# A change to a kernel

A Trainium2 kernel in raw Bass. Each change is traced through the code before it is run; then its result is given, and at the end why.

## The inputs

From the reference program:

~~~python
D_MODEL = 1024
BATCH = 1
SEQ = 256
DEPTH = 2
N_HEADS = 16
HEAD_DIM = D_MODEL // N_HEADS
N_KV_GROUPS = 4
HEADS_PER_GROUP = N_HEADS // N_KV_GROUPS
N_BRANCH = 3
CMP_LEN = 32
CMP_STRIDE = 16
CMP_HIDDEN = 4 * HEAD_DIM
SLC_LEN = 64
SLC_TOP_N = 16
WINDOW = 512
Q_BLOCK = 64
D_FF = 2816
CONV_WIDTH = 3
RMS_EPS = 1e-6
NEG_INF = -1e30
FORCE_SCORE = 1e30
GRID_W = 64
CTX_LEN = 256
N_MIXERS = 3
Q_BLOCK_2 = 128
ROPE_BASE = 10000.0
NORM_EPS = 1e-6
DIFF_DH = 64
DIFF_HEADS = D_MODEL // (2 * DIFF_DH)
GQA_DH = 128
GQA_HEADS = D_MODEL // GQA_DH
GQA_KV_HEADS = max(GQA_HEADS // 4, 1)
GQA_GROUP = GQA_HEADS // GQA_KV_HEADS
GLA_HEADS = 4
GLA_DK = D_MODEL // 2
GLA_DV = D_MODEL
GLA_DK_H = GLA_DK // GLA_HEADS
GLA_DV_H = GLA_DV // GLA_HEADS
GLA_GATE_RANK = 16
GLA_TAU = 16.0
GLA_CHUNK = 64
FFN_HIDDEN = ((8 * D_MODEL // 3 + 255) // 256) * 256
N_A = len(range(0, DEPTH, N_MIXERS))
N_B = len(range(1, DEPTH, N_MIXERS))
N_C = len(range(2, DEPTH, N_MIXERS))
def setup_inputs(seed=0):
    out = dict(first_inputs(seed))
    for name, value in second_inputs(seed + 1).items():
        if name != "x":
            out[name + "_2"] = value
    return out
def setup_inputs(seed=0):
    import zlib
    import numpy as np
    out = dict(_drawn_inputs(seed))
    spreads = {}
    factors = {'ada_b': 2.814,
     'kv_norm_g': 3.07,
     'kv_ada_b': 8.0,
     'cmp_pos': 3.199,
     'ada_b_2': 5.0,
     'norm1_g_2': 8.0,
     'norm2_g_2': 8.0,
     'diff_q_norm_2': 8.0,
     'diff_k_norm_2': 8.0,
     'diff_lambda_q1_2': 64.0,
     'diff_lambda_k1_2': 64.0,
     'diff_lambda_q2_2': 8.0,
     'diff_lambda_k2_2': 8.0,
     'diff_subln_2': 8.0,
     'gqa_q_norm_2': 8.0,
     'gqa_k_norm_2': 8.0}
    for name, (base, spread) in spreads.items():
        noise = np.random.default_rng([zlib.crc32(name.encode()), seed]).standard_normal(out[name].shape)
        drawn = base * np.exp(spread * noise) if base else spread * noise
        out[name] = jnp.asarray(drawn.astype(out[name].dtype))
    for name, factor in factors.items():
        out[name] = (out[name] * factor).astype(out[name].dtype)
    return out
~~~

## The kernel

This version passes the check below. Parts that the changes do not touch are left out, as marked.

~~~python
from contextlib import ExitStack, contextmanager
import concourse.bass as bass
import numpy as np
from concourse import mybir
F32 = mybir.dt.float32
F32R = mybir.dt.float32r
ALU = mybir.AluOpType
ACT = mybir.ActivationFunctionType
AX_X = mybir.AxisListType.X
P = 128
D = 1024
KC = D // P
SEQ = 256
FF = 2816
FC = FF // P
UNIT = 2048
WCOL = UNIT // KC
RING = 3
ADA_RING = 2
EPS = 1e-6
DH = 64
# ... lines 22 to 27 left out
MASKED = -1e30
GELU_SCALE = (2.0 / np.pi) ** 0.5
GRID_W = 64
# ... lines 31 to 36 stand in the diff
        self.marks = {}
        self.now = {}
    def done(self, ins, sem, label=None, by=1):
        ins.then_inc(sem, by)
        self.now[sem.name] = self.now.get(sem.name, 0) + by
        if label is not None:
            assert label not in self.marks, label
            self.marks[label] = self.now[sem.name]
    def at(self, label):
        return 1 if self.known is None else self.known[label]
def trace(nc, t, io, out, stop):
    ctx = ExitStack()
    with ctx:
        def sb(name, shape, dt=F32):
            return ctx.enter_context(nc.sbuf_tensor(name, shape, dt))
        def sem(name):
            return ctx.enter_context(nc.semaphore(name))
        stage = sb("stage", [P, RING, UNIT])
        w_hi = sb("w_hi", [P, RING, UNIT], F32R)
        w_lo = sb("w_lo", [P, RING, UNIT], F32R)
        ada = sb("ada", [P, ADA_RING, UNIT])
        xs = sb("xs", [P, 4, D])
        h_hi = sb("h_hi", [P, KC * 512], F32R)
        h_lo = sb("h_lo", [P, KC * 512], F32R)
# ... lines 61 to 66 left out
        cols = sb("cols", [P, 512])
        modv = sb("modv", [P, 32, 16])
        modc = sb("modc", [P, 3, 16])
        ada_row = sb("ada_row", [P, 512])
        sel = sb("sel", [P, 4])
        cond = sb("cond", [P, 2, KC, 32])
        stat = sb("stat", [P, 32])
        w2 = sb("w2", [P, 4, DH])
# ... lines 75 to 79 left out
        w_landed = [sem(f"w_landed{i}") for i in range(RING)]
        ada_landed = [sem(f"ada_landed{i}") for i in range(ADA_RING)]
        hi_done = sem("hi_done")
        lo_done = sem("lo_done")
        w_used = sem("w_used")
        ada_used = sem("ada_used")
        ada_rowed = sem("ada_rowed")
        ada_sum = sem("ada_sum")
        ada_col = sem("ada_col")
        part_done = [sem(f"part_done{i}") for i in range(3)]
        silu_done = sem("silu_done")
        mid_done = sem("mid_done")
        mhi_done = sem("mhi_done")
# ... lines 93 to 98 stand in the diff
        dve_s = sem("dve_s")
        act_s = sem("act_s")
        pool_s = sem("pool_s")
        stored = sem("stored")
        class Sub:
            pass
        col_at = {}
        pieces = []
        ncol = 0
        for name in ("ada_b", "kv_ada_b", "ada_b_2", "norm_g", "kv_norm_g", "norm1_g_2", "norm2_g_2",
                     "a_conv", "c", "c_2", "c_ctx_2", "cmp_pos", "diff_subln_2"):
            n = int(np.prod(io[name].shape)) // P
            flat = io[name]
# ... lines 112 to 121 left out
                flat = flat.rearrange("a b c (r q) -> (a b c r) q", q=P)
            col_at[name] = ncol
            pieces.append((ncol, n, flat))
# ... lines 125 to 131 stand in the diff
            if v < 11:
                return col_at["kv_ada_b"] + (v - 9) * KC
            if v < 20:
                return col_at["ada_b"] + (v - 2) * KC
            return col_at["ada_b_2"] + (v - 20) * KC
        def ada_src(v):
            if v < 9:
                return io["ada_w"][0], v
            if v < 11:
                return io["kv_ada_w"], v - 9
            if v < 20:
                return io["ada_w"][1], v - 11
            return io["ada_w_2"][(v - 20) // 6], (v - 20) % 6
# ... lines 145 to 151 stand in the diff
                     ks=[3, 4, 5, 6, 7, 0, 1, 2] if kind == "diff" else list(range(KC)), w_in=w_in, w_out=w_out, T=T, v=N["vec"], nvec=nvec, v0=v0, u=N["unit"], c=N["chunk"],
                     b=N["bstep"], sc=N["silu"], sb=list(N["step"]), g_pre=g_pre, g_post=g_post, weight=weight,
                     post=g_post is not None, units=steps * parts, bsteps=bsteps)
            N["unit"] += steps * parts + bsteps
            N["vec"] += nvec
            N["chunk"] += 2 * steps if kind in ("ffn", "conv") else 0
            N["bstep"] += bsteps
            if kind == "ffn":
                N["silu"] += 2 * steps
            for q in range(parts if kind in ("ffn", "conv") else 0):
                N["step"][q] += steps
            subs.append(s)
        subs = []
        half, one = 0.5, 1.0
        add("ffn", io["ffn_w_in"][0, 0], io["ffn_w_out"][0, 0], 256, 5, 0, norm_col(0, 0, 0), norm_col(0, 0, 1), half, 11, 2, 11)
        add("conv", io["a_w_in"][0], io["a_w_out"][0], 256, 4, 3, norm_col(0, 1, 0), norm_col(0, 1, 1), one, 4, 3, 4)
        add("ffn", io["ffn_w_in"][0, 1], io["ffn_w_out"][0, 1], 256, 5, 6, norm_col(0, 2, 0), norm_col(0, 2, 1), half, 11, 2, 11)
        add("kv", io["kv_w"], None, 256, 0, 9, col_at["kv_norm_g"], None, one, 6, 1, 0)
        add("ffn", io["ffn_w_in"][1, 0], io["ffn_w_out"][1, 0], 256, 5, 11, norm_col(1, 0, 0), norm_col(1, 0, 1), half, 11, 2, 11)
        add("nsa", io["b_w_in"][0], io["b_w_out"][0], 256, 0, 14, norm_col(1, 1, 0), norm_col(1, 1, 1), one, 5, 1, 4)
        add("ffn", io["ffn_w_in"][1, 1], io["ffn_w_out"][1, 1], 256, 5, 17, norm_col(1, 2, 0), norm_col(1, 2, 1), half, 11, 2, 11)
# ... lines 173 to 179 stand in the diff
            while prev >= 0 and (not subs[prev]["bsteps"] or tt >= subs[prev]["Td"] // P):
                prev -= 1
            return None if prev < 0 else (f"s{prev}", "x", tt, 1)
        n_units = subs[-1]["u"] + subs[-1]["units"] + subs[-1]["bsteps"]
# ... lines 184 to 187 left out
        def for_b(eng, s, f):
            if s["bsteps"] == FC // 2:
                for j in range(RING):
                    f(j, None)
                with eng.Fori(1, 3) as i:
                    for j in range(RING):
                        f(j, i)
                for j in range(3 * RING, s["bsteps"]):
                    f(j, None)
            else:
                for j in range(s["bsteps"]):
# ... lines 199 to 204 stand in the diff
        flat_gate = gate_b[:, :, :].rearrange("p c d -> p (c d)")
        flat_diag = diag[:, :, :].rearrange("p h d -> p (h d)")
        flat_ada = ada[:, :, :].rearrange("p s n -> p (s n)")
        flat_astat = astat[:, :, :, :].rearrange("p b k r -> p (b k r)")
        class Wide:
            def __init__(w, s):
                w.diff = s["kind"] == "diff"
                w.dh = 64 if w.diff else 128
                w.hh = WCOL // w.dh
                w.rope = io["rope64"] if w.diff else io["rope128"]
# ... lines 215 to 230 left out
            def nat(w, n):
                return mid[:, 8192 + n % 2 * D:8192 + n % 2 * D + w.tiles(n) * WCOL]
# ... lines 233 to 281 left out
        def h_at(buf, s, k, tt, n=1):
# ... lines 283 to 293 left out
        at = [KEEP]
# ... lines 295 to 312 left out
        qT = mid[:, 2048:4096].rearrange("p (c t) -> p c t", c=KC)
# ... lines 314 to 320 left out
        def _(sp):
            def load_unit(u, src, k, i=None, per=0, n=None):
                s = u % RING
                if u >= RING or i is not None:
                    sp.wait_ge(lo_done, u - RING + 1 + (0 if i is None else i * per))
                dst = stage[:, s, 0:k * (n or UNIT // k)].rearrange("p (k n) -> p k n", k=k)
                sp.dma_start(dst, src).then_inc(w_landed[s], 16)
            def load_vec(v, src, j, half, i=None):
# ... lines 329 to 335 stand in the diff
                    c0 = j * D if i is None else i * D + j * D
                    a = src[q * 2 * P:(q + 1) * 2 * P, bass.ds(c0, D)].rearrange("(k p) n -> p k n", p=P)
                    sp.dma_start(ada[:, s, :].rearrange("p (k n) -> p k n", k=2), a).then_inc(ada_landed[s], 16)
            def col_unit(w, c0):
                return w[:, bass.ds(c0, WCOL)].rearrange("(k p) n -> p k n", p=P)
# ... lines 341 to 343 left out
            for at, rows, flat in pieces:
                done = 0
                while done < rows:
                    k = min(rows - done, P - (at + done) % P)
                    r = (at + done) % P
                    c = (at + done) // P * P
                    sp.dma_start(diag[r:r + k, 0, c:c + P], flat[done:done + k, :]).then_inc(rows_landed, 16)
# ... lines 351 to 365 stand in the diff
            cmp_late = []
            late = []
            def single_vec(v):
                for w in late:
                    load_vec(w, *ada_src(w), 1)
                late.clear()
                if v is not None:
                    load_vec(v, *ada_src(v), 0)
                    late.append(v)
            def load_tables(s):
                w = Wide(s)
                prev = subs[s["n"] - 1]
                sp.wait_ge(pe_s, t.at((f"s{prev['n']}", "gate", prev["Td"] // 256 - 1, 1)))
                for k in range(2):
                    sp.dma_start(flat_diag[:, k * 256:k * 256 + 2 * w.dh].rearrange("p (t d) -> p t d", t=2),
                                 w.rope[k].rearrange("(t p) d -> p t d", p=P)).then_inc(tables_landed, 16)
                for k in range(2):
                    src = io[w.norms[k]][0].partition_broadcast(P).unsqueeze(1).broadcast_to([P, w.hh, w.dh])
                    sp.dma_start(flat_diag[:, 512 + k * 256:768 + k * 256].rearrange("p (h d) -> p h d", d=w.dh),
                                 src).then_inc(tables_landed, 16)
                if w.diff:
                    for k, name in enumerate(("q1", "k1", "q2", "k2")):
                        sp.dma_start(lam_in[:, k, :], io[f"diff_lambda_{name}_2"][0].partition_broadcast(P)).then_inc(lam_landed, 16)
            def b_units(s, u):
                def one_unit(j, i):
                    r0 = j * 2 * P if i is None else i * (RING * 2 * P) + j * 2 * P
                    load_unit(u + j, row_unit(s["w_out"], r0), 2, i, RING)
                    if j == 1 and i is None:
                        single_vec(None)
                for_b(sp, s, one_unit)
            for s in subs:
                u = s["u"]
                if s["kind"] == "ffn":
                    src, j0 = ada_src(s["v"]) if s["nvec"] else (None, 0)
                    def block3(k0, i):
# ... lines 401 to 420 stand in the diff
                            u += 1
                        single_vec(s["v"] + k)
                    b_units(s, u)
                elif s["kind"] in ("kv", "nsa", "diff", "gqa"):
                    if s["kind"] in ("diff", "gqa"):
                        load_tables(s)
                    for k in range(s["units"]):
                        if s["kind"] == "nsa" and k == 4:
                            load_unit(u + k, s["w_in"][:, D:D + 48].rearrange("(k p) n -> p k n", p=P), KC, n=48)
                        else:
                            load_unit(u + k, col_unit(s["w_in"], k * WCOL), KC)
                    if s["kind"] == "kv":
# ... lines 433 to 436 left out
            for tt in range(2):
                sp.wait_ge(dve_s, t.at(x_mark(len(subs), tt)))
                sp.dma_start(out[0, tt * P:(tt + 1) * P, :], xs[:, tt, :]).then_inc(stored, 16)
            sp.wait_ge(stored, 32)
# ... lines 441 to 497 left out
        def _(act):
            a = nc.scalar
            def split(n, i=None, per=0):
                if i is None and n >= n_units:
                    return
                s = n % RING
                k = 0 if i is None else i * per
                act.wait_ge(w_landed[s], 16 * (n // RING + 1) + (0 if i is None else i * (16 * per // RING)))
                if n >= RING or i is not None:
                    act.wait_ge(w_used, n - RING + 1 + k)
                a.copy(w_hi[:, s, :], stage[:, s, :]).then_inc(hi_done, 1)
            def mid_split(s, j, i=None, first=False):
                T = s["Td"]
                o = s["slots"]
                slot = j % RING
                c = 2 * j * T if i is None else i * (2 * RING * T) + 2 * j * T
                k = 0 if i is None else i * RING
# ... lines 515 to 517 left out
                elif j >= RING or i is not None:
                    act.wait_ge(w_used, u - RING + 1 + k)
# ... lines 520 to 525 left out
                elif s["kind"] not in ("ffn", "conv"):
                    act.wait_ge(act_s, t.at((f"s{s['n']}", "o")))
                elif i is None:
                    act.wait_ge(mid_done, s["c"] + (2 * j + 2 if j < RING else 2 * s["bsteps"]))
# ... lines 530 to 540 left out
                t.done(a.activation(st(0, tt, 3), st(0, tt, 1), ACT.Sqrt, scale=1.0 / D, bias=st(0, tt, 2)), act_s, (tag, "root", tt))
            def x_norm(prev, s, tt):
# ... lines 543 to 549 stand in the diff
                for h in range(2):
                    if mark is not None:
                        act.wait_ge(dve_s, t.at((mark[0], "x", tt, h)))
                    t.done(a.activation(junk(h), xs[:, tt, h * 512:(h + 1) * 512], ACT.Square, accum_out=st(1, tt, h)),
                           act_s, (tag, "xss", tt, h))
                act.wait_ge(dve_s, t.at((tag, "xmean0", tt)))
                act.wait_ge(act_s, t.at((tag, "xss", tt, 1)))
                t.done(a.activation(st(1, tt, 3), st(1, tt, 1), ACT.Sqrt, scale=1.0 / D, bias=st(1, tt, 2)), act_s, (tag, "xroot", tt))
                act.wait_ge(dve_s, t.at((tag, "rstd", tt)))
                t.done(a.activation(xn(tt)[:, 512:1024], xs[:, tt, 512:1024], ACT.Copy, scale=st(1, tt, 4)), act_s, (tag, "xnb", tt))
# ... lines 560 to 568 left out
            def first_half(prev, s):
                for tt in (2, 3):
                    x_norm(prev, s, tt)
                for k in s["ks"][0:5]:
                    hi_pair(s, k, 1)
            def boundary(prev, s):
# ... lines 575 to 579 left out
                nu = s["u"]
                if n_prev:
                    split(nu)
# ... lines 583 to 588 stand in the diff
                for tt in range(n_prev):
                    y_stats(prev, tt)
                    if tt == n_prev - 1 and s["T"] == 512:
                        act.wait_ge(w_used, nu)
                        for k in s["ks"][5:] if early_half(s) else s["ks"][0:2]:
                            hi_pair(s, k, s["cs"][0])
                    x_norm(prev, s, tt)
# ... lines 596 to 605 left out
                if n_prev:
                    split(nu + 1)
# ... lines 608 to 683 left out
            def wide_act(s, tag):
# ... lines 685 to 688 left out
                for n in range(s["units"] + 1):
                    if n < s["units"]:
                        split(u + n + AHEAD)
                        nt = w.tiles(n)
                        halves = (1, 0) if w.diff and n == 0 else range(nt // 2)
                        for half in halves:
# ... lines 695 to 700 left out
                            else:
                                c0 = (n - w.nk) * WCOL
                                dst = w.v[:, 2 * half:2 * half + 2, c0:c0 + WCOL]
                                b = b.rearrange("p (k c) -> p k c", k=2)
                            t.done(a.copy(dst, b), act_s, (tag, "ev", n, half))
                        if n < w.nk:
# ... lines 707 to 709 left out
                            t.done(a.activation(w.sq[:, 0:nt * WCOL], w.nat(n), ACT.Square), act_s, (tag, "sq", n))
# ... lines 711 to 714 left out
                    if 0 <= i < w.nk:
                        act.wait_ge(pe_s, t.at((tag, "ut", i)))
# ... lines 717 to 723 stand in the diff
                    diff_act(s, tag, w)
                else:
# ... lines 726 to 783 left out
            act.wait_ge(dve_s, t.at("cols"))
            act.wait_ge(pool_s, t.at("ones"))
# ... lines 786 to 795 stand in the diff
                    boundary(subs[si - 1] if si else None, s)
                if s["kind"] == "ffn":
                    table(ACT.Silu)
                u, c = s["u"], s["c"]
                T = s["T"]
                if s["kind"] == "ffn":
                    def step(j, i=None):
                        per = 6
                        split(u + 2 * j + 2, i, per)
# ... lines 805 to 813 left out
                        split(u + 2 * j + 3, i, per)
                    for_steps(act, s, lambda j0, i: [step(j, i) for j in range(3)])
                    step(9)
                    if T == 256:
                        mid_split(s, 0)
                    step(10)
                elif s["kind"] == "conv":
                    for j in range(4):
                        for q in range(3):
                            split(u + 3 * j + q + 2)
                    mid_split(s, 0)
                elif s["kind"] == "kv":
# ... lines 826 to 845 left out
                nxt = subs[si + 1] if si + 1 < len(subs) else None
# ... lines 847 to 850 left out
        def _(dve):
            v = nc.vector
            def split(n, i=None, per=0):
                if i is None and n >= n_units:
                    return
                s = n % RING
                dve.wait_ge(hi_done, n + 1 + (0 if i is None else i * per))
                v.tensor_tensor(w_lo[:, s, :], stage[:, s, :], w_hi[:, s, :].bitcast(F32), ALU.subtract).then_inc(lo_done, 1)
            def mid_split(s, j, i=None):
                T = s["Td"]
# ... lines 861 to 864 left out
                dve.wait_ge(mhi_done, s["b"] + j + 1 + (0 if i is None else i * RING))
                v.tensor_tensor(h_lo[:, r], mid[:, bass.ds(c, 2 * T)], h_hi[:, r].bitcast(F32), ALU.subtract).then_inc(mlo_done, 1)
            def vec_row(vi, i=None):
                dve.wait_ge(ada_used, (rv(vi) + 1) * VEC_UNITS + (0 if i is None else i * VEC_UNITS))
                v.tensor_copy(ada_row[:, :], bank[4][:, :]).then_inc(ada_rowed, 1)
            def vec_col(vi, i=None):
                dve.wait_ge(ada_sum, rv(vi) + 1 + (0 if i is None else i))
# ... lines 872 to 880 left out
                ins.then_inc(ada_col, 1)
            def mod_in(s, tag):
                dve.wait_ge(ada_col, rv(s["v0"] + 1) + 1)
                for st in range(s["T"] // 256):
                    g = cols[:, s["g_pre"]:s["g_pre"] + 8]
                    t.done(v.scalar_tensor_tensor(out=modc[:, s["A"], 8 * st:8 * st + 8], in0=modv[:, s["v0"] + 1, 8 * st:8 * st + 8],
                                                  scalar=1.0, in1=g, op0=ALU.add, op1=ALU.mult), dve_s, (tag, "A", st))
# ... lines 888 to 918 left out
            def x_norm(s, tt, meanwhile=()):
                tag = f"s{s['n']}"
                for f in meanwhile[0:1]:
                    f()
                mean(1, tt, (tag, "xss", tt, 0), (tag, "xmean0", tt))
                for f in meanwhile[1:]:
                    f()
                inverse(1, tt, (tag, "xroot", tt), (tag, "rstd", tt))
                t.done(v.tensor_scalar(xn(tt)[:, 0:512], xs[:, tt, 0:512], st(1, tt, 4), None, ALU.mult), dve_s, (tag, "xn", tt))
            def affine(s, k, tt, src_tag):
                tag = f"s{s['n']}"
                dve.wait_ge(pe_s, t.at((src_tag, "tr", tt, k // 4)))
                if s["A"]:
                    if tt:
                        dve.wait_ge(pool_s, t.at((tag, "lo", group_of(s, k, 0), 0)))
                    else:
                        dve.wait_ge(pool_s, t.at((src_tag, "lo", group_of(subs[s["n"] - 1], k, 0), 0)))
                        dve.wait_ge(pool_s, t.at((src_tag, "lo", group_of(subs[s["n"] - 1], k, 1), 1)))
                t.done(v.tensor_scalar(h32(s, k, tt), xt(s, tt, k), modc[:, s["A"], k:k + 1], modv[:, s["v0"], k:k + 1], ALU.mult, ALU.add),
                       dve_s, (tag, "h32", k, tt))
            def affine_pair(s, k, c):
# ... lines 940 to 944 left out
                t.done(v.tensor_scalar(h32_pair(k), xt_pair(c, k), modc[:, s["A"], 8 * c + k:8 * c + k + 1],
                                       modv[:, s["v0"], 8 * c + k:8 * c + k + 1], ALU.mult, ALU.add), dve_s, (tag, "h32", k, c))
            def first_half(s):
                mod_in(s, f"s{s['n']}")
                for tt in (2, 3):
                    x_norm(s, tt)
                for k in s["ks"]:
                    affine_pair(s, k, 1)
            def boundary(prev, s):
# ... lines 954 to 959 left out
                nu = s["u"]
                one = [lambda k=k, tt=tt: affine(s, k, tt, tag) for tt in range(2) for k in range(KC)]
                pair = [lambda k=k, c=c: affine_pair(s, k, c) for c in (s["cs"][1:] if early_half(s) else s["cs"]) for k in s["ks"]]
# ... lines 963 to 970 stand in the diff
                    y_update(prev, tt)
                    if s["T"] == 256:
                        x_norm(s, tt, one[0:4] if tt == 1 else ())
                    elif n_prev == 2:
                        x_norm(s, tt)
                    else:
                        x_norm(s, tt, pair[0:2] if tt == 2 else pair[2:4] if tt == 3 else ())
                if n_prev:
                    for f in one[4:] if s["T"] == 256 else pair if n_prev == 2 else pair[4:]:
                        f()
                    split(nu + 1)
            def gate(s, tag, st):
                if st == 0:
                    dve.wait_ge(ada_col, rv(s["v0"] + 2) + 1)
                gv = modv[:, s["v0"] + 2, 8 * st:8 * st + 8]
                if s["post"]:
                    t.done(v.scalar_tensor_tensor(out=modc[:, 2, 8 * st:8 * st + 8], in0=gv, scalar=s["weight"],
                                                  in1=cols[:, s["g_post"]:s["g_post"] + 8], op0=ALU.mult, op1=ALU.mult), dve_s, (tag, "G", st))
# ... lines 989 to 996 left out
            def kv_dve(s, tag):
                u = s["u"]
                for n in range(6):
                    split(u + n + AHEAD)
                    if n < 2 and s["n"] + 1 < len(subs):
                        for k in range(KC):
                            affine(subs[s["n"] + 1], k, n, tag)
# ... lines 1004 to 1011 left out
                for kv in range(2):
                    for c in range(16):
                        dve.wait_ge(dve_s, t.at((tag, "ev", kv, 1)))
                        src = kc2[:, kv, :, 2 * c:2 * c + CMP_STRIDE * (N_CMP - 1) + 1:CMP_STRIDE]
                        col = col_at["cmp_pos"] + kv * 16 + c
# ... lines 1017 to 1026 stand in the diff
                dve.wait_ge(dve_s, t.at((tag, "poly")))
                t.done(v.tensor_tensor(hx3, hx3, hx, ALU.mult), dve_s, (tag, "gin"))
                dve.wait_ge(act_s, t.at((tag, "tanh")))
                v.scalar_tensor_tensor(out=gT, in0=hx2, scalar=1.0, in1=hx, op0=ALU.add, op1=ALU.mult).then_inc(ada_col, 1)
            def nsa_dve(s, tag):
                u = s["u"]
                for n in range(5):
                    split(u + n + AHEAD)
                dve.wait_ge(pool_s, t.at(("distances", 1)))
                dve.wait_ge(act_s, t.at((tag, "gexp")))
                t.done(v.tensor_scalar(gsig[:, :, :], gsig[:, :, :], 1.0, None, ALU.add), dve_s, (tag, "g1"))
# ... lines 1038 to 1040 left out
                for J in range(len(jobs) + 1):
                    if J < len(jobs):
# ... lines 1043 to 1048 left out
                        for r in range(R):
                            slope = 2.0 ** (-8.0 * (g * R + r + 1) / HEADS)
                            sc = bank[2 * b + r % 2][:, r // 2 * 256:r // 2 * 256 + nk]
                            ins = v.scalar_tensor_tensor(out=probs[b][:, r, 0:nk], in0=d, scalar=slope, in1=sc, op0=ALU.mult, op1=ALU.add)
# ... lines 1053 to 1079 left out
            def wide_dve(s, tag):
# ... lines 1081 to 1083 left out
                dve.wait_ge(tables_landed, 64 if w.diff or subs[0]["kind"] == "gqa" else 128)
# ... lines 1085 to 1148 left out
            def diff_dve(s, tag, w):
# ... lines 1150 to 1179 left out
                t.done(v.tensor_scalar(ada_row[:, 32:64], ada_row[:, 0:32], 1.0 / P, EPS, ALU.mult, ALU.add), dve_s, (tag, "omean"))
# ... lines 1181 to 1202 left out
                        dve.wait_ge(dve_s, t.at((tag, "inv", i)))
                        t.done(v.tensor_scalar(probs_g[b], probs_g[b], astat[:, b, 3, 0:1], None, ALU.mult), dve_s, (tag, "p", i))
# ... lines 1205 to 1215 stand in the diff
                    if not early_half(s):
                        mod_in(s, tag)
                    if s["kind"] == "kv" and si + 1 < len(subs):
                        mod_in(subs[si + 1], f"s{si + 1}")
                    boundary(subs[si - 1] if si else None, s)
                u, c, T = s["u"], s["c"], s["T"]
                if s["kind"] == "ffn":
                    def step(j, i=None):
                        split(u + 2 * j + 2, i, 6)
                        split(u + 2 * j + 3, i, 6)
# ... lines 1226 to 1232 left out
                            o = (2 * j + q) * T if i is None else i * (6 * T) + (2 * j + q) * T
                            v.tensor_tensor(mid[:, bass.ds(o, T)], silu_t[:, q, 0:T], bank[2 + q][:, 0:T], ALU.mult).then_inc(mid_done, 1)
# ... lines 1235 to 1243 stand in the diff
                        if j == 10 and T == 256:
# ... lines 1245 to 1251 stand in the diff
                        gate(s, tag, 0)
                        gate(s, tag, 1)
                elif s["kind"] == "conv":
                    w0 = col_at["a_conv"]
                    for j in range(4):
                        split(u + 3 * j + 2)
                        split(u + 3 * j + 3)
                        split(u + 3 * j + 4)
                        if j == 3:
                            gate(s, tag, 0)
                        for q in range(2):
# ... lines 1263 to 1278 left out
                            w = lambda m: cols[:, w0 + m * KC + k:w0 + m * KC + k + 1]
# ... lines 1280 to 1311 left out
                nxt = subs[si + 1] if si + 1 < len(subs) else None
# ... lines 1313 to 1315 left out
        def _(pe):
            m = nc.tensor
            def vec_acc(vi, half, i=None):
                b = 0 if vi < 20 else 1
                for q in (2 * half, 2 * half + 1):
                    n = rv(vi) * VEC_UNITS + q
                    s = n % ADA_RING
                    pe.wait_ge(ada_landed[s], 16 * (n // ADA_RING + 1) + (0 if i is None else i * (16 * VEC_UNITS // ADA_RING)))
# ... lines 1324 to 1329 left out
                    ins.then_inc(ada_used, 1)
            def vec_sum(vi, i=None):
                k = 0 if i is None else i
                if vi or i is not None:
                    pe.wait_ge(ada_col, rv(vi) + k)
                pe.wait_ge(ada_rowed, rv(vi) + 1 + k)
                for c in range(4):
                    ins = m.matmul(bank[5][:, 4 * c:4 * c + 4], ada_row[:, c * P:(c + 1) * P], sel[:, :], start=True, stop=True)
                ins.then_inc(ada_sum, 1)
# ... lines 1339 to 1352 left out
            def turn(s, tt):
                tag = f"s{s['n']}"
                for h in range(2):
                    pe.wait_ge(*((act_s, t.at((tag, "xnb", tt))) if h else (dve_s, t.at((tag, "xn", tt)))))
                    for k in range(4 * h, 4 * h + 4):
                        ins = m.transpose(xt(s, tt, k), xn(tt)[:, k * P:(k + 1) * P], ident[:, :])
                    t.done(ins, pe_s, (tag, "tr", tt, h))
# ... lines 1360 to 1365 left out
            def down(s, tag, vec, after, after_s):
                T = s["Td"]
# ... lines 1368 to 1371 left out
                if vec is None:
                    pe.wait_ge(ada_col, rv(s["v"] + s["nvec"] - 1) + 1)
# ... lines 1374 to 1381 left out
                def products(j, i, tt, kcs=(0, 1), halves=((0, 1),)):
                    slot, ms = (u + j) % RING, j % RING
                    for hs in halves:
                        for kc in kcs:
                            first = i is None and j == 0 and kc == 0
# ... lines 1387 to 1397 left out
                def step(j, i):
# ... lines 1399 to 1404 left out
                if vec is not None:
# ... lines 1406 to 1410 left out
                    pe.wait_ge(ada_col, rv(vec) + 1)
# ... lines 1412 to 1435 left out
            def rows_product(s, tag, dst, slot, tt, width, first):
                T, ks = s["T"], s["ks"]
                if first and T == 512 and tt // 2 == s["cs"][0]:
                    pe.wait_ge(pool_s, t.at(lo_mark(s, ks[-1], tt // 2)))
                for k in ks:
                    if first:
# ... lines 1442 to 1448 left out
            def kv_pe(s, tag):
                u, T = s["u"], s["T"]
                for n in range(6):
                    pe.wait_ge(lo_done, u + n + 1)
                    for q in range(2):
# ... lines 1454 to 1457 left out
                        if n in (3, 5):
                            ins = rows_product(s, tag, bank[2 * (n % 2)][:, q * 256:(q + 1) * 256], (u + n) % RING, q, WCOL, False)
                            if q:
                                ins.then_inc(w_used, 1)
                        else:
                            ins = cols_product(s, bank[2 * (n % 2) + q], (u + n) % RING, q, n == 0 and q == 0)
                            if q:
                                ins.then_inc(w_used, 1)
# ... lines 1466 to 1472 stand in the diff
                    if q == 0 and s["n"] + 1 < len(subs):
                        pe.wait_ge(pool_s, t.at(lo_mark(subs[s["n"] + 1], KC - 1)))
                    for c in range(KC):
                        for hc in range(2):
                            ins = m.matmul(bank[4 + hc][:, kv * NB:(kv + 1) * NB],
                                           ada[:, n % ADA_RING, c * 256 + hc * P:c * 256 + (hc + 1) * P],
# ... lines 1479 to 1485 stand in the diff
                                 start=(hc == 0), stop=(hc == 1), tile_position=(0, 64 * half))
                for g in range(GROUPS):
                    for hc in range(2):
                        ins = m.matmul(bank[5][0:N_CMP, g * DH:(g + 1) * DH], gT[:, hc, NB + g * N_CMP:NB + (g + 1) * N_CMP],
                                       w2[:, 2 + hc, :], start=(hc == 0), stop=(hc == 1))
                t.done(ins, pe_s, (tag, "kc"))
                pe.wait_ge(act_s, t.at((tag, "kept")))
            def nsa_pe(s, tag):
                u, T = s["u"], s["T"]
                for n in range(4):
                    pe.wait_ge(lo_done, u + n + 1)
                    for q in range(2):
                        if n >= 2:
                            pe.wait_ge(act_s, t.at((tag, "ev", n - 2, q)))
                        ins = cols_product(s, bank[2 * (n % 2) + q], (u + n) % RING, q, n == 0 and q == 0)
# ... lines 1501 to 1506 left out
                for tt in range(2):
                    ins = rows_product(s, tag, bank[0][:, 48 * tt:48 * tt + 48], (u + 4) % RING, tt, 48, False)
# ... lines 1509 to 1550 left out
            def wide_pe(s, tag):
# ... lines 1552 to 1586 left out
                for J in range(len(jobs) + 3):
# ... lines 1588 to 1610 left out
                    if 0 <= J - 3:
# ... lines 1612 to 1616 left out
                        for kt in range(4 - k0):
                            fl = dict(start=(kt == 0), stop=(kt == 3 - k0))
# ... lines 1619 to 1640 left out
            for b in range((ncol + P - 1) // P):
                rows = min(P, ncol - b * P)
                ins = m.transpose(bank[0][:, b * P:b * P + rows], diag[0:rows, 0, b * P:(b + 1) * P], ident[0:rows, 0:rows])
# ... lines 1644 to 1650 stand in the diff
            def fills(s):
# ... lines 1652 to 1662 stand in the diff
                    for part in range(parts):
                        n = u + parts * j + part
                        pe.wait_ge(lo_done, n + 1 + k * parts)
                        for q in range(2):
                            if s["kind"] == "ffn":
# ... lines 1668 to 1676 left out
                            ins = cols_product(s, bank[banks[part] + q], n % RING, q, first and part == 0 and q == 0)
# ... lines 1678 to 1681 left out
                early = s["kind"] == "ffn" and T == 256
                if s["kind"] == "ffn":
# ... lines 1684 to 1708 stand in the diff
                    for j in range(4):
                        if j:
# ... lines 1711 to 1717 left out
                elif s["kind"] == "kv":
# ... lines 1719 to 1724 left out
                if s["kind"] in ("ffn", "conv") and not early:
                    for k in range(s["Td"] // 256):
                        gate(s, tag, k)
                nxt = subs[si + 1] if si + 1 < len(subs) else None
                n_tiles = s["Td"] // P
# ... lines 1730 to 1736 stand in the diff
                        vec_acc(nxt["v"], 0)
                    if not early_half(nxt):
                        turn(nxt, n_tiles - 1)
    return t
NAMES = ["x", "c", "ada_w", "ada_b", "norm_g", "ffn_w_in", "ffn_w_out", "a_w_in", "a_conv", "a_w_out", "kv_norm_g",
         "kv_ada_w", "kv_ada_b", "kv_w", "cmp_pos", "cmp_w1", "cmp_w2", "b_w_in", "b_w_out", "c_2", "ctx_2", "c_ctx_2",
         "ada_w_2", "ada_b_2", "norm1_g_2", "norm2_g_2", "ffn_w_gu_2", "ffn_w_down_2", "diff_w_in_2", "diff_w_out_2",
# ... lines 1744 to 1753 left out
def program(nc, shapes, marks):
    io = {n: nc.dram_tensor(f"in_{n}", shapes[n], F32, kind="ExternalInput").ap() for n in NAMES + ["rope64", "rope128"]}
    out = nc.dram_tensor("out_0", (1, SEQ, D), F32, kind="ExternalOutput").ap()
    return trace(nc, Tally(marks), io, out, STOP).marks
# ... lines 1758 to 1769 left out
~~~

## The check

Each version is built for the chip and then run in the instruction-level simulator with its race detector on. The run must end, and the outputs must be finite and agree with the reference within bounds. A version can fail by a data race, a semaphore race, a deadlock, NaN or inf, wrong values, a read of memory that it has not written, or a refusal by the build. The simulator fills memory that was never written with NaN and refuses most reads of bytes that still belong to an earlier tile.

## Change 1, to the kernel above

~~~diff
--- before.py
+++ after.py
@@ -31,6 +31,7 @@
 LAMBDA_INIT = 0.2
 AHEAD = 2
 VEC_UNITS = 4
+CMP_AT = 16
 class Tally:
     def __init__(self, marks=None):
         self.known = marks
@@ -93,6 +94,7 @@
         mlo_done = sem("mlo_done")
         rows_landed = sem("rows_landed")
         x_landed = sem("x_landed")
+        late_landed = sem("late_landed")
         tables_landed = sem("tables_landed")
         lam_landed = sem("lam_landed")
         pe_s = sem("pe_s")
@@ -125,7 +127,7 @@
             ncol += n
         assert ncol <= 512
         def rv(v):
-            return v if v < 17 else v + 1
+            return v if v < CMP_AT else v + 1
         def bias_col(v):
             if v < 9:
                 return col_at["ada_b"] + v * KC
@@ -145,7 +147,7 @@
         def norm_col(layer, sub, which):
             return col_at["norm_g"] + ((layer * 3 + sub) * 2 + which) * KC
         plan = [("prologue",)]
-        N = dict(unit=0, vec=3, chunk=0, bstep=0, silu=0, step=[0, 0, 0])
+        N = dict(unit=0, vec=2, chunk=0, bstep=0, silu=0, step=[0, 0, 0])
         def add(kind, w_in, w_out, T, nvec, v0, g_pre, g_post, weight, steps, parts, bsteps, Td=None):
             hb, slots = (2048, 0) if len(subs) in (4, 5, 6) else (0, 0 if (Td or T) == 512 else 2048)
             s = dict(n=len(subs), kind=kind, Td=Td or T, hb=hb, slots=slots, A=1 if len(subs) == 4 else 0, xb=0 if T == 256 and len(subs) not in (3, 4) else 4, cs=(1, 0) if kind == "diff" else (0, 1),
@@ -173,7 +175,7 @@
         add("diff", io["diff_w_in_2"][0], io["diff_w_out_2"][0], 512, 0, 20, col_at["norm1_g_2"], None, one, 12, 1, 4)
         add("ffn", io["ffn_w_gu_2"][0], io["ffn_w_down_2"][0], 512, 5, 23, col_at["norm2_g_2"], None, one, 11, 2, 11)
         add("gqa", io["gqa_w_in_2"][0], io["gqa_w_out_2"][0], 512, 0, 26, col_at["norm1_g_2"] + KC, None, one, 6, 1, 4, Td=256)
-        add("ffn", io["ffn_w_gu_2"][1], io["ffn_w_down_2"][1], 256, 0, 29, col_at["norm2_g_2"] + KC, None, one, 11, 2, 11)
+        add("ffn", io["ffn_w_gu_2"][1], io["ffn_w_down_2"][1], 256, 1, 29, col_at["norm2_g_2"] + KC, None, one, 11, 2, 11)
         subs = subs[:stop]
         def x_mark(si, tt):
             prev = si - 1
@@ -199,6 +201,8 @@
                     f(j, None)
         def y_bank(T, tt, h):
             return bank[(4 + 2 * tt + h) % 8]
+        def has_vec(s, i):
+            return s["nvec"] == 5 or s["nvec"] == 1 and i is None
         def unit_part(s, tag, n, q):
             return (w_used, s["u"] + n + 1) if q else (pe_s, t.at((tag, "pu", n)))
         nsa_jobs = [(g, tt, br, N_CMP if br == 0 else (tt + 1) * P) for g in range(GROUPS) for tt in range(2) for br in (1, 2, 0)]
@@ -329,7 +333,7 @@
                 for q in (2 * half, 2 * half + 1):
                     n = rv(v) * VEC_UNITS + q
                     s = n % ADA_RING
-                    if v == 27 and i is None:
+                    if v == subs[7]["v"] and i is None:
                         sp.wait_ge(pe_s, t.at(("ada", "free")))
                     if n >= ADA_RING or i is not None:
                         sp.wait_ge(ada_used, n - ADA_RING + 1 + (0 if i is None else i * VEC_UNITS))
@@ -351,15 +355,16 @@
                     n += 16
                     done += k
             t.marks["small_rows"] = n
-            sp.dma_start(w2[:, :, :], io["cmp_w2"].rearrange("k (h p) d -> p (k h) d", p=P)).then_inc(x_landed, 16)
             sp.dma_start(xs[:, 0:2, :], io["x"][0].rearrange("(t p) d -> p t d", p=P)).then_inc(x_landed, 16)
-            sp.dma_start(xs[:, 2:4, :], io["ctx_2"][0].rearrange("(t p) d -> p t d", p=P)).then_inc(x_landed, 16)
-            for v in range(3):
-                load_vec(v, *ada_src(v), 0)
-                load_vec(v, *ada_src(v), 1)
+            load_vec(0, *ada_src(0), 0)
+            for k in range(RING):
+                load_unit(k, subs[0]["w_in"][:, k % 2 * FF + k // 2 * WCOL:k % 2 * FF + (k // 2 + 1) * WCOL].rearrange("(k p) n -> p k n", p=P), KC)
+            load_vec(0, *ada_src(0), 1)
+            load_vec(1, *ada_src(1), 0)
+            load_vec(1, *ada_src(1), 1)
             def load_cmp(kv):
                 for q in range(2):
-                    n = 17 * VEC_UNITS + 2 * kv + q
+                    n = CMP_AT * VEC_UNITS + 2 * kv + q
                     sp.wait_ge(ada_used, n - ADA_RING + 1)
                     src = io["cmp_w1"][kv][q * D:(q + 1) * D, :].rearrange("(c p) h -> p c h", p=P)
                     sp.dma_start(ada[:, n % ADA_RING, :].rearrange("p (c h) -> p c h", c=KC), src).then_inc(ada_landed[n % ADA_RING], 16)
@@ -401,20 +406,24 @@
                         for k in range(3):
                             c0 = k * WCOL if i is None else i * (3 * WCOL) + k * WCOL
                             c1 = FF + k * WCOL if i is None else i * (3 * WCOL) + (FF + k * WCOL)
-                            load_unit(u + 2 * k, col_unit(s["w_in"], c0), KC, i, 6)
-                            load_unit(u + 2 * k + 1, col_unit(s["w_in"], c1), KC, i, 6)
+                            if i is not None or u + 2 * k >= RING:
+                                load_unit(u + 2 * k, col_unit(s["w_in"], c0), KC, i, 6)
+                            if i is not None or u + 2 * k + 1 >= RING:
+                                load_unit(u + 2 * k + 1, col_unit(s["w_in"], c1), KC, i, 6)
                             if i is None and cmp_late:
                                 load_cmp(cmp_late.pop())
-                            if k < 2 and s["nvec"]:
+                            if k < 2 and has_vec(s, i):
                                 load_vec(s["v"], src, j0, k, i)
                     for_steps(sp, s, block3)
                     for k in (9, 10):
                         load_unit(u + 2 * k, col_unit(s["w_in"], k * WCOL), KC)
                         load_unit(u + 2 * k + 1, col_unit(s["w_in"], FF + k * WCOL), KC)
-                        if s["nvec"]:
+                        if s["nvec"] == 5:
                             single_vec(s["v"] + k - 6)
                     b_units(s, u + 22)
                 elif s["kind"] == "conv":
+                    sp.dma_start(w2[:, :, :], io["cmp_w2"].rearrange("k (h p) d -> p (k h) d", p=P)).then_inc(late_landed, 16)
+                    sp.dma_start(xs[:, 2:4, :], io["ctx_2"][0].rearrange("(t p) d -> p t d", p=P)).then_inc(late_landed, 16)
                     for k in range(4):
                         for part in (1, 2, 0):
                             load_unit(u, col_unit(s["w_in"], part * D + k * WCOL), KC)
@@ -543,7 +552,10 @@
                 tag = f"s{s['n']}"
                 mark = x_mark(s["n"], tt)
                 if mark is None:
-                    act.wait_ge(x_landed, 48)
+                    if tt < 2:
+                        act.wait_ge(x_landed, 16)
+                    else:
+                        act.wait_ge(late_landed, 32)
                     if prev:
                         act.wait_ge(mid_done, prev["c"] + 2 * FC // 2)
                         act.wait_ge(w_used, prev["u"] + prev["units"])
@@ -583,6 +595,8 @@
                 else:
                     for tt in range(2):
                         x_norm(prev, s, tt)
+                    split(nu)
+                    split(nu + 1)
                     for tt in range(2):
                         for k0, n in groups(s, tt):
                             hi(s, k0, n, tt)
@@ -717,7 +731,7 @@
                         for c in range(2):
                             k = w.tiles(i) * P
                             if w.diff and i == 0 and c == 0:
-                                act.wait_ge(ada_used, (rv(26) + 1) * VEC_UNITS)
+                                act.wait_ge(ada_used, (rv(s["v"] - 1) + 1) * VEC_UNITS)
                             ins = a.copy(w.dest(i, c), bank[4 + c][:, 0:k])
                         t.done(ins, act_s, (tag, "evu", i))
                 if w.diff:
@@ -786,10 +800,7 @@
             for b, name in enumerate(("c", "c_2")):
                 a.activation(cond[:, b, :, 0], cols[:, col_at[name]:col_at[name] + KC], ACT.Silu)
             t.done(a.activation(cond[:, 1, :, 1], cols[:, col_at["c_ctx_2"]:col_at["c_ctx_2"] + KC], ACT.Silu), act_s, "cond")
-            split(0)
-            split(1)
             table(ACT.Sqrt)
-            act.wait_ge(x_landed, 48)
             for si, s in enumerate(subs):
                 tag = f"s{si}"
                 if s["A"] == 0:
@@ -963,8 +974,6 @@
                 if n_prev:
                     split(nu)
                 else:
-                    for tt in range(2):
-                        x_norm(s, tt)
                     for f in one:
                         f()
                 for tt in range(n_prev):
@@ -1017,10 +1026,10 @@
                         ins = v.tensor_scalar(blk[:, kv, c, :].rearrange("p (g n) -> p g n", g=GROUPS), src,
                                               cols[:, col:col + 1], None, ALU.add)
                     t.done(ins, dve_s, (tag, "blk", kv))
-                dve.wait_ge(ada_sum, 18)
+                dve.wait_ge(ada_sum, CMP_AT + 1)
                 v.tensor_copy(hx[:, 0, :], bank[4][:, 0:2 * NB])
                 v.tensor_copy(hx[:, 1, :], bank[5][:, 0:2 * NB]).then_inc(ada_rowed, 1)
-                dve.wait_ge(ada_rowed, 18)
+                dve.wait_ge(ada_rowed, CMP_AT + 1)
                 t.done(v.tensor_tensor(hx2, hx, hx, ALU.mult), dve_s, (tag, "sq"))
                 dve.wait_ge(dve_s, t.at((tag, "sq")))
                 t.done(v.tensor_scalar(hx3, hx2, 0.044715, 1.0, ALU.mult, ALU.add), dve_s, (tag, "poly"))
@@ -1205,11 +1214,13 @@
             for b in range((ncol + P - 1) // P):
                 dve.wait_ge(pe_s, t.at("cols_t"))
             t.done(v.tensor_copy(cols[:, 0:ncol], bank[0][:, 0:ncol]), dve_s, "cols")
-            for vi in range(3):
+            for tt in range(2):
+                x_norm(subs[0], tt)
+            split(0)
+            split(1)
+            for vi in range(2):
                 vec_row(vi)
                 vec_col(vi)
-            split(0)
-            split(1)
             for si, s in enumerate(subs):
                 tag = f"s{si}"
                 if s["A"] == 0:
@@ -1235,9 +1246,9 @@
                     def block3(j0, i):
                         for j in range(3):
                             step(j, i)
-                            if j == 1 and s["nvec"]:
+                            if j == 1 and has_vec(s, i):
                                 vec_row(s["v"], i)
-                        if s["nvec"]:
+                        if has_vec(s, i):
                             vec_col(s["v"], i)
                     for_steps(dve, s, block3)
                     for j in (9, 10):
@@ -1245,7 +1256,7 @@
                             gate(s, tag, 0)
                             mid_split(s, 0)
                         step(j)
-                        if s["nvec"]:
+                        if s["nvec"] == 5:
                             vec_row(s["v"] + j - 6)
                             vec_col(s["v"] + j - 6)
                     if T == 512:
@@ -1466,7 +1477,7 @@
                             else:
                                 t.done(ins, pe_s, (tag, "pu", n))
                 for q in range(VEC_UNITS):
-                    n = 17 * VEC_UNITS + q
+                    n = CMP_AT * VEC_UNITS + q
                     kv = q // 2
                     pe.wait_ge(ada_landed[n % ADA_RING], 16 * (n // ADA_RING + 1))
                     pe.wait_ge(dve_s, t.at((tag, "blk", kv)))
@@ -1479,7 +1490,8 @@
                                            blk[:, kv, q % 2 * KC + c, :], start=(q % 2 == 0 and c == 0), stop=(q % 2 == 1 and c == KC - 1))
                     ins.then_inc(ada_used, 1)
                 m.matmul(bank[6][0:64, 0:64], ones[:, 0:64], ones[:, 0:64], start=True, stop=True).then_inc(ada_sum, 1)
-                pe.wait_ge(ada_col, 18)
+                pe.wait_ge(ada_col, CMP_AT + 1)
+                pe.wait_ge(late_landed, 32)
                 for half in range(2):
                     for hc in range(2):
                         m.matmul(bank[6 + half][64 * half:64 * half + 64, 0:NB], w2[:, hc, :], gT[:, hc, 0:NB],
@@ -1644,7 +1656,10 @@
             t.done(ins, pe_s, "cols_t")
             pe.wait_ge(act_s, t.at("cond"))
             pe.wait_ge(pool_s, t.at(("sel", 3, 1)))
-            for vi in range(3):
+            pe.wait_ge(dve_s, t.at("cols"))
+            for tt in range(2):
+                turn(subs[0], tt)
+            for vi in range(2):
                 vec_acc(vi, 0)
                 vec_acc(vi, 1)
                 vec_sum(vi)
@@ -1652,11 +1667,6 @@
                 return s is not None and s["n"] > 0 and s["nvec"] > 0 and s["xb"] == 0
             for si, s in enumerate(subs):
                 tag = f"s{si}"
-                if si == 0:
-                    pe.wait_ge(dve_s, t.at("cols"))
-                    pe.wait_ge(ada_col, 3)
-                    for tt in range(2):
-                        turn(s, tt)
                 u, c, T = s["u"], s["c"], s["T"]
                 def up_step(j, i, parts, banks, first, also=None):
                     k = 0 if i is None else i * 3
@@ -1684,25 +1694,25 @@
                     def block3(j0, i):
                         for j in range(3):
                             first = i is None and j == 0
-                            if j < 2 and s["nvec"] and not first:
+                            if j < 2 and has_vec(s, i) and not first:
                                 vec_acc(s["v"], j, i)
                             up_step(j, i, 2, (0, 2), first,
                                     {(0, 0): (lambda: vec_acc(s["v"], 0),)} if first and s["nvec"] and not fills(s) else None)
-                        if s["nvec"]:
+                        if has_vec(s, i):
                             vec_sum(s["v"], i)
                     for_steps(pe, s, block3)
                     v9, v10 = s["v"] + 3, s["v"] + 4
                     also = {}
-                    if s["nvec"]:
+                    if s["nvec"] == 5:
                         vec_acc(v9, 0)
                     up_step(9, None, 2, (0, 2), False)
-                    if s["nvec"]:
+                    if s["nvec"] == 5:
                         vec_acc(v9, 1)
                         also[0, 1] = (lambda: vec_sum(v9), lambda: vec_acc(v10, 0))
                     if early:
                         also[1, 0] = (lambda: gate(s, tag, 0),)
                     up_step(10, None, 2, (0, 2), False, also)
-                    if s["nvec"] and not early:
+                    if s["nvec"] == 5 and not early:
                         vec_acc(v10, 1)
                         vec_sum(v10)
                 elif s["kind"] == "conv":
@@ -1730,7 +1740,7 @@
                 def after(tt):
                     if nxt and n_tiles == 4 and tt >= 2:
                         turn(nxt, tt - 2)
-                down(s, tag, s["v"] + 4 if early and s["nvec"] else None, after, nxt)
+                down(s, tag, s["v"] + 4 if early and s["nvec"] == 5 else None, after, nxt)
                 if nxt:
                     turn(nxt, n_tiles - 2)
                     if fills(nxt):
~~~

### Trace

1. The hunks in order.
- `CMP_AT = 16`, new semaphore `late_landed`, and `rv` splitting at 16 instead of 17.
- `vec=2` shifts every `s["v"]` by one. The last ffn gets nvec 1.
- New `has_vec`. The guard in `load_vec` becomes `subs[7]["v"]`.
- SP prologue: w2 and ctx leave `x_landed`, units 0 to 2 are loaded early, and two vectors replace three.
- `load_cmp` is renumbered. `block3` skips units below RING, and vector loads use `has_vec`.
- Conv on SP loads w2 and xs tiles 2, 3 on `late_landed`.
- ACT: `x_norm` waits change, `split(0)`/`split(1)` move after x_norm, and the `ada_used` wait in the wide part is renumbered.
- DVE: x_norm of s0 moves to the prologue before the splits and vectors. The cmp waits are renumbered.
- PE: cmp is renumbered with a `late_landed` wait, `turn` of s0 moves ahead of the vectors, and the `ada_col, 3` wait goes. The nvec tests in the ffn change.

2. Vector numbers by hand, from vec=2: s0 2–6, conv 7–10, s2 11–15, kv v=16, s4 16–20, nsa v=21, s6 21–25, diff v=26, s8 26–30, gqa v=31, s10 31. The total is 32, as before (0–31). Does the cmp slot fall in place? rv(15)=15 and rv(16)=17, so slot 16 is free, between s2 and s4, exactly where kv runs. The cmp chunks are n=64..67, after 63 and before rv(16)*4=68. `ada_sum`, `ada_rowed` and `ada_col` each stand at 16 before cmp and 17 after, which matches `CMP_AT + 1`.

3. Is each vector made before its consumer?
- s0 (v0=0): `mod_in` waits rv(1)+1=2, met by the prologue. Its gate waits for vector 2 at count 3, made in s0's first block; the DVE gate stands at j==10.
- conv (v0=3) needs 3, 4 and gate 5, all from s0.
- s2 needs 6, 7 and gate 8. Vectors 7 and 8 come from conv.
- kv needs 9, 10 from conv. Its extra `mod_in(subs[4])` needs 11, 12 from s2.
- nsa needs 14, 15 from s2 and gate 16 from s4.
- s6 needs 17, 18, 19 from s4. diff needs 20 from s4 and 21, 22 from s6.
- s8 needs 23–25 from s6. gqa needs 26–28 from s8.
- s10 needs 29, 30 from s8 and gate 31 from itself.
No consumer precedes its producer.

4. In the loops the source and the condition are fixed while i moves. Does any trio cross a boundary? The trios are 2–4, 11–13, 16–18, 21–23 and 26–28. `ada_src` puts them in ada_w[0], ada_w[1] columns 0–2, ada_w[1] columns 5–7, ada_w_2[0] columns 1–3 and ada_w_2[1] columns 0–2. The test `vi < 20` is constant in each, and rv is linear in each. All stay inside one tensor.

5. SP prologue. `load_vec(0,…,0)` takes n=0,1 with no wait. Units 0, 1, 2 come from columns 0, FF and WCOL: the formula gives k=0→0, k=1→FF, k=2→256. That equals block3's 2k / 2k+1 order. Unit 3 is the first that block3 loads (`u + 2*k + 1 >= RING` with k=1), waiting lo_done≥1. Units 0 to 2 are each loaded once, so `w_landed[s]` reads 16 for each.

6. Deadlock in the prologue? SP blocks at n=2 on ada_used 1, from PE. PE waits for cond, sel, cols, then `turn`, which needs DVE "xn" and ACT "xnb". DVE's x_norm needs ACT "xss" and "xroot". ACT, after cond, enters boundary(None, s0), waits `x_landed, 16` (DMA issued before any ada wait) and trades with DVE. Then ACT does split(0), split(1) on units already issued, and DVE split(0), split(1) follow on hi_done 1, 2. Then DVE vec_row(0) waits ada_used 4, which PE supplies after turn. No cycle appears.

7. Does the earlier turn overwrite a bank in use? s0 has xb 0: sixteen 128-column pieces fill banks 0–3. Bank 0 holds the cols transpose, read by DVE under label "cols", and PE now waits `t.at("cols")` before turn. Vectors use banks 4 and 5, away from these. The affine reads run after mod_in on DVE.

8. The removed `pe.wait_ge(ada_col, 3)`: what else did it hold? vec_acc(2) overwrites bank 4, read by DVE vec_row(1). vec_sum(1) on PE already waited ada_rowed 2, earlier in the same queue. Bank 5: vec_sum(2) waits ada_col rv(2)=2, the finish of vec_col(1). `ada_row` is rewritten by vec_row(2) after vec_col(1), which waited for ada_sum 2. Closed.

9. `late_landed`: two DMAs, total 32. Readers of xs tiles 2, 3: ACT x_norm with mark None (s7, tt≥2; x_mark finds no sub with Td over 256) waits 32. DVE follows through "xss". The w2 reader is PE in kv, with `pe.wait_ge(late_landed, 32)` before the first matmul, and the kc matmuls come later on the same queue. Conv's issue on SP precedes both and itself waits for nothing. Removing ACT's global wait strands no printed reader; s0's wait of 16 covers its single x DMA.

10. s10 with nvec 1. `fills(s10)` is now true (n=10, xb 0), so vec_acc(31,0) runs after turn(s10,0). Does it hit bank 4 while y tile 0 is read? turn waits for xn and xnb of tile 0, which follow y_update(tile 0), so banks 4, 5 are drained. Then vec_acc(31,1) at j=1 of the first trip, vec_row at j==1 and vec_col after the block all pair up. Fori trips have i set and do nothing. SP loads both halves once, n=128..131. In `down`, vec is None and waits rv(31+1-1)+1=33, supplied by the first block.

11. Could the new s10 load meet `ada` as scratch? The diff guards move consistently: ACT waits for vector 25, the last before diff, and SP's "free" wait stands at v=26. The printed evacuation into `w.dest` tests `w.diff` for ada reuse; whether gqa touches `flat_ada` lies in left-out lines. SP reaches these loads only after lo_done reaches the late gqa output units, though that alone is no full proof.

12. Forecast: no fault appears on the printed lines. The riskiest new access is vec_acc of vector 31 into bank 4 at the gqa boundary, closed by `turn(nxt, n_tiles - 2)` and its xn/xnb waits. Next is the reordered bank 0 use, closed by the "cols" wait. Remaining doubt is the hidden use of `ada` in gqa and hidden literals. The change should pass.

Verdict before the run: it passes the check (chance of passing: 83 in 100).

### Result

The version failed with a data race.

~~~text
RaceCondition: Single-core race (core 0)
READ(modc) without proper synchronization with prior op WRITE(modc) which is DVE instruction #16, but this READ is only synchronized with DVE instructions through #15.
Prior Instruction I-4637 : DVE TensorScalarPtr wait:S[ada_col]>=2 out=[dt.float32@modc_set:[[48, 128], [1, 8]]] in=[dt.float32@modv_set+16:[[512, 128], [1, 8]], 1, dt.float32@cols_set+256:[[512, 128], [1, 8]]] op0=AluOpType.add reverse0=False op1=AluOpType.mult reverse1=False apply_transpose=False is_tensor_scalar_addr=False is_scalar_tensor_tensor=True is_tensor_tensor_scan=False negate_second_output=False  update:S[dve_s]++1
Current Instruction I-4639 : DVE TensorScalarPtr wait:S[pe_s]>=2 out=[dt.float32@mid_set+4096:[[11264, 128], [1, 128]]] in=[dt.float32@bank_set:[[4096, 128], [1, 128]], dt.float32@modc_set:[[48, 128], [1, 1]], dt.float32@modv_set:[[512, 128], [1, 1]]] op0=AluOpType.mult reverse0=False op1=AluOpType.add reverse1=False apply_transpose=False is_tensor_scalar_addr=False is_scalar_tensor_tensor=False is_tensor_tensor_scan=False negate_second_output=False  update:S[dve_s]++1
~~~

## Trying a fix

The message names one engine on both sides. The DVE write I-4637 is `mod_in` of s0: it waits `ada_col` 2, reads `cols` as `g` and writes `modc[:, s["A"], ...]` under the label (tag, "A", 0). The read I-4639 is the first `affine`, whose wait is only on PE's transpose, `pe_s` 2. Before the change, `boundary` ran both `x_norm` calls between them, and their later DVE results came after A, so waits on those covered it. The change moved `x_norm` into the prologue. PE's `turn` now follows only "xn" and "xnb", both older than A, and nothing waits for A itself; DVE queue order is not completion. The repair must make DVE wait for A on `dve_s` before the `one` list. The branch without a previous sub is the place, since the other printed boundaries still run `x_norm` after `mod_in`, as does `first_half`.

~~~diff
--- before.py
+++ after.py
@@ -975,4 +975,5 @@
                     split(nu)
                 else:
+                    dve.wait_ge(dve_s, t.at((f"s{s['n']}", "A", 0)))
                     for f in one:
                         f()
~~~

The new wait names the mark that `mod_in` sets on the same queue just before, so it cannot deadlock, and it orders all sixteen `affine` reads after the write. No count changes. `modv` of vectors 0 and 1 is already covered by `ada_col` 2. The remaining risk is a second fault behind this one: the use of `ada` during gqa, or a left-out literal that still assumes the old vector numbers. Those leave moderate doubt. Chance of passing: 84 in 100.

The patched version passed the check.

The pass confirms that the missing wait was the fault, and that neither the new vector numbering nor the last ffn's vector 31 fails this check; the patched version was not run on a chip. The patch cures the fault and undoes no part of the change. No second place to mend shows in the printed code.

## Why change 1 failed

The deciding rule comes from the Trainium skill's VectorE page: the drain between two VectorE instructions does not make a same-engine read-after-write safe, and a per-partition scalar operand was measured stale without a semaphore. Here the first `affine` takes a column of `modc` as such an operand soon after the write, so a chip could read it stale. In that measurement one intervening VectorE instruction removed the stale read, and what I-4638 is, between the two instructions named, is not shown. Before the change, `turn` waited for an `xn` made after `mod_in`, so the `pe_s` wait protected `affine`: the `dve_s` count that `turn` waited for included the increment of A.

The trace in hindsight. Step 7 went wrong. It closed with "The affine reads run after mod_in on DVE", which takes queue order for completion, and only PSUM banks were under examination. Step 12's "no fault appears on the printed lines" and its forecast of a pass fell with it. Step 8 asked what the removed `pe.wait_ge(ada_col, 3)` had held, but no step asked what the x_norm removed from DVE's `else` branch had stood between. Step 3 checked vector production, not the wait of the reader of `modc`.

Step 6's order of events holds, and it already places x_norm and turn before the vectors, so before `mod_in`, which needs `ada_col` 2. The bank 4 question in step 10 and the `ada` doubt in step 11 lie in lines that the patched version shares, and it passed.

To carry over. When work is moved earlier on a VectorE queue, check each write and read it used to separate: an operand that an earlier VectorE instruction wrote, scalar or tensor, needs an explicit drain or a wait on that write or on something ordered after it, and a wait on another engine covers it only if that engine's signal still depends on the write.
